# A change to a kernel

A Trainium2 kernel in Tile. Each change is traced through the code before it is run; then its result is given, and at the end why.

## The inputs

From the reference program:

~~~python
D_MODEL = 1024
BATCH = 1
SEQ = 256
DEPTH = 1
HEAD_DIM = 64
N_HEADS_MOBA = 8
N_HEADS_SB = 8
D_MOBA = N_HEADS_MOBA * HEAD_DIM
D_SB = N_HEADS_SB * HEAD_DIM
MOBA_BLOCK = 256
MOBA_TOP_K = 3
Q_CHUNK = 128
ROPE_THETA = 500000.0
ROPE_DIM = HEAD_DIM // 4
D_FF = 2816
FFN_RES = 0.5
EPS = 1e-6
D_IN = 3 * D_MOBA + 3 * D_SB + 2 * D_MODEL
NEG = -1e30
kernel_name = "hybrid_moba_stickbreaking_macaron"
_drawn_inputs = setup_inputs
def setup_inputs(seed: int = 0) -> dict:
    key = jax.random.key(seed)
    ks = jax.random.split(key, 18)
    def w(k, shape, fan_in):
        return jax.random.normal(k, shape, jnp.float32) * fan_in ** -0.5
    def gain(k):
        return 1.0 + 0.05 * jax.random.normal(k, (DEPTH, D_MODEL), jnp.float32)
    return {
        "x": jax.random.normal(ks[0], (BATCH, SEQ, D_MODEL), jnp.float32),
        "positions": jnp.broadcast_to(jnp.arange(SEQ, dtype=jnp.int32), (BATCH, SEQ)),
        "ffn1_norm": gain(ks[1]),
        "ffn1_w_gate": w(ks[2], (DEPTH, D_MODEL, D_FF), D_MODEL),
        "ffn1_w_up": w(ks[3], (DEPTH, D_MODEL, D_FF), D_MODEL),
        "ffn1_w_down": w(ks[4], (DEPTH, D_FF, D_MODEL), D_FF),
        "mix_norm": gain(ks[5]),
        "w_in": w(ks[6], (DEPTH, D_MODEL, D_IN), D_MODEL),
        "b_gate": 0.02 * jax.random.normal(ks[7], (DEPTH, 2 * D_MODEL), jnp.float32),
        "w_branch_moba": w(ks[8], (DEPTH, D_MOBA, D_MODEL), D_MOBA),
        "w_branch_sb": w(ks[9], (DEPTH, D_SB, D_MODEL), D_SB),
        "w_out": w(ks[10], (DEPTH, D_MODEL, D_MODEL), D_MODEL),
        "ffn2_norm": gain(ks[11]),
        "ffn2_w_gate": w(ks[12], (DEPTH, D_MODEL, D_FF), D_MODEL),
        "ffn2_w_up": w(ks[13], (DEPTH, D_MODEL, D_FF), D_MODEL),
        "ffn2_w_down": w(ks[14], (DEPTH, D_FF, D_MODEL), D_FF),
        "final_norm": 1.0 + 0.05 * jax.random.normal(ks[15], (D_MODEL,), jnp.float32),
    }
def setup_inputs(seed=0):
    import zlib
    import numpy as np
    out = dict(_drawn_inputs(seed))
    spreads = {}
    factors = {'b_gate': 8.0, 'ffn2_norm': 3.029}
    for name, (base, spread) in spreads.items():
        noise = np.random.default_rng([zlib.crc32(name.encode()), seed]).standard_normal(out[name].shape)
        drawn = base * np.exp(spread * noise) if base else spread * noise
        out[name] = __import__('jax').numpy.asarray(drawn.astype(out[name].dtype))
    for name, factor in factors.items():
        out[name] = (out[name] * factor).astype(out[name].dtype)
    return out
~~~

## The kernel

This version passes the check below.

~~~python
from contextlib import ExitStack
import concourse.bass as bass
import concourse.tile as tile
from concourse import mybir
from concourse.masks import make_identity
from concourse._compat import with_exitstack
F32 = mybir.dt.float32
F32R = mybir.dt.float32r
BF16 = mybir.dt.bfloat16
I32 = mybir.dt.int32
AF = mybir.ActivationFunctionType
ALU = mybir.AluOpType
AX = mybir.AxisListType
PSUM = bass.MemoryType.PSUM
P = 128
T = 256
D = 1024
FF = 2816
KD = D // P
FB = FF // 256
KF = FF // P
HD = 64
NH = 8
EPS = 1e-6
NEG = -1e30
CH = 2
N_TILES = 376
W_IN = FB * KD + 2 * KF
W_BR = W_IN + 10 * KD
W_OUT = W_BR + 16
W_FFN2 = W_OUT + 2 * KD
TAIL = 4
WB = 10
D_HIDDEN = 6
D_HIDDEN0 = 13
D_TURN = 10
D_READY = 7
D_NORM0 = 9
D_NORM = 4
D_MERGE = 8
D_FIRST = (0, 8)
D_RMS1 = 15
AHEAD0 = 4
N_WARM = 11
D_LANE = 11
D_MOBA = (7, 5, 7)
D_STICK = (7, 6, 6, 6)
AHEAD = 7
INV_FREQ = [
    float.fromhex(s)
    for s in (
        "0x1.0p+0", "0x1.8d275ep-3", "0x1.34119p-5", "0x1.ddee9cp-8",
        "0x1.72ba44p-10", "0x1.1f91fp-12", "0x1.be2188p-15", "0x1.5a0f4ep-17",
    )
]
def _inv_two_pi_pieces(n):
    from fractions import Fraction
    rest = 1 / Fraction(
        "6.283185307179586476925286766559005768394338798750211641949889184615632812572417997256"
    )
    out = []
    for _ in range(n):
        e = 0
        while rest * Fraction(2) ** e < 2048:
            e += 1
        piece = Fraction(int(rest * Fraction(2) ** e)) / Fraction(2) ** e
        out.append(float(piece))
        rest -= piece
    return out
TURNS = _inv_two_pi_pieces(5)
TWO_PI = 6.2831850
class Weave:
    def __init__(self):
        self.now = 0
        self.tasks = []
    def add(self, gen, delay=0, long=False):
        self.tasks.append([self.now + delay, gen, long])
    def begin(self, gen):
        self.add(gen, next(gen))
    def _step(self, task):
        try:
            d = next(task[1])
        except StopIteration:
            self.tasks.remove(task)
            return True
        task[0] = self.now + max(d, 1)
        return d > 0
    def tick(self):
        self.now += 1
        for task in sorted(self.tasks, key=lambda task: task[2]):
            if task[0] <= self.now and self._step(task) and task[2]:
                return
    def flush(self, long=False):
        while any(long or not task[2] for task in self.tasks):
            self.now += 1
            for task in list(self.tasks):
                if long or not task[2]:
                    self._step(task)
class Weights:
    def __init__(self, nc, pool, early, stream, gain, bufs, ahead):
        self.early = early
        self.nc, self.pool, self.stream, self.gain = nc, pool, stream, gain
        self.bufs, self.ahead = bufs, ahead
        self.loaded = self.ready = self.freed = self.at = 0
        self.raw, self.parts = {}, {}
    def load(self, n, tiles=0):
        n = min(n, N_TILES // CH)
        while self.loaded < n * CH + tiles:
            c, j = divmod(self.loaded, CH)
            if j == 0:
                nm = f"raw{c}"
                self.raw[c] = self.early(nm) if c < 6 else self.pool.tile([P, CH * 512], F32, name=nm, tag="raw", bufs=3)
            step = 1 if c < 4 else CH
            s = slice(j * 512, (j + step) * 512)
            self.nc.sync.dma_start(self.raw[c][:, s], self.stream[c, :, s])
            self.loaded += step
    def split(self):
        i = self.ready
        self.load(i // CH + 1)
        raw = self.raw[i // CH][:, i % CH * 512:i % CH * 512 + 512]
        hi = self.pool.tile([P, 512], F32R, name=f"wh{i}", tag="wh", bufs=self.bufs)
        lo = self.pool.tile([P, 512], F32R, name=f"wl{i}", tag="wl", bufs=self.bufs)
        g = self.gain(i)
        if g is None:
            self.nc.scalar.copy(hi, raw)
            self.nc.vector.tensor_sub(lo, raw, hi.bitcast(F32))
        else:
            self.nc.scalar.activation(hi, raw, AF.Copy, scale=g)
            self.nc.vector.scalar_tensor_tensor(lo, raw, g, hi.bitcast(F32), op0=ALU.mult, op1=ALU.subtract)
        self.parts[i] = hi, lo
        self.ready += 1
        if i % CH == CH - 1:
            del self.raw[i // CH]
            self.load(i // CH + 1 + 3)
    def pump(self):
        if self.ready < min(self.freed + self.bufs, self.at + self.ahead, N_TILES):
            self.split()
    def get(self, i):
        self.at = max(self.at, i)
        while self.ready <= i:
            assert self.ready < self.freed + self.bufs
            self.split()
        return self.parts[i]
    def done(self, i):
        assert i == self.freed
        self.freed += 1
        del self.parts[i]
@with_exitstack
def hybrid_layer_kernel(ctx, tc, x, xt, pos, gains, g_final, bgate, wstream, out):
    nc = tc.nc
    ctx.enter_context(tc.manual_schedule(engines={mybir.EngineType.PE, mybir.EngineType.SP}))
    ordered = ExitStack()
    ordered.enter_context(tc.manual_schedule())
    consts = ctx.enter_context(tc.tile_pool(name="consts", bufs=1))
    wpool = ctx.enter_context(tc.tile_pool(name="wpool", bufs=1))
    work = ctx.enter_context(tc.tile_pool(name="work", bufs=1))
    psum = ctx.enter_context(tc.tile_pool(name="psum", bufs=1, space=PSUM))
    def acc_bank(nm):
        return psum.tile([P, 512], F32, name=nm, tag="acc", bufs=3)
    def y_bank(nm):
        return psum.tile([P, 512], F32, name=nm, tag="y", bufs=1)
    def two_banks(nm):
        return psum.tile([P, 1024], F32, name=nm, tag="pr", bufs=2)
    def big(nm, dt=F32R):
        return work.tile([P, 1024], dt, name=nm, tag="big", bufs=24)
    def wide(nm, w=768):
        return work.tile([P, w], F32, name=nm, tag="f", bufs=4)
    def wide_r(nm):
        return work.tile([P, 768], F32R, name=nm, tag="r", bufs=4)
    def row512(nm):
        return work.tile([P, 512], F32, name=nm, tag="tok", bufs=4)
    h = [consts.tile([P, D], F32, name=f"h{t}") for t in range(2)]
    gk = consts.tile([P, 3 * KD], F32, name="gk")
    posi = consts.tile([P, 2], I32, name="posi")
    def gain(i):
        for n, (lo, hi) in enumerate(((0, FB * KD), (W_IN, W_BR), (W_FFN2, W_FFN2 + FB * KD))):
            if lo <= i < hi:
                k = n * KD + (i - lo) % KD
                return gk[:, k:k + 1]
        return None
    W = Weights(nc, wpool, lambda nm: big(nm, F32), wstream, gain, WB, AHEAD0)
    xin = [big(f"xin{j}", F32) for j in range(2)]
    def load_x(k0, k1):
        s = slice(k0 % 4 * T, k0 % 4 * T + (k1 - k0) * T)
        nc.sync.dma_start(xin[k0 // 4][:, s], xt[:, k0 * T:k1 * T])
    load_x(0, 1)
    nc.sync.dma_start(gk, gains)
    W.load(0, 1)
    load_x(1, 2)
    W.load(1)
    load_x(2, 4)
    W.load(2)
    load_x(4, 6)
    W.load(2, 1)
    load_x(6, 8)
    W.load(3)
    nc.sync.dma_start(h[0], x[0:P, :])
    W.load(6)
    nc.sync.dma_start(h[1], x[P:T, :])
    nc.sync.dma_start(posi, pos)
    nc.scalar.preload_act_table_set("silu_and_others")
    zeros = consts.tile([P, P], BF16, name="zeros")
    nc.vector.memset(zeros, 0.0)
    ident = consts.tile([P, P], F32, name="ident")
    make_identity(nc, ident)
    identb = consts.tile([P, P], BF16, name="identb")
    nc.gpsimd.tensor_copy(identb, ident)
    mask_a = consts.tile([P, 2, P], BF16, name="mask_a")
    nc.gpsimd.memset(mask_a, 0.0)
    mask_b = consts.tile([P, 2, P], BF16, name="mask_b")
    nc.gpsimd.memset(mask_b, 0.0)
    for j in range(2):
        nc.gpsimd.affine_select(out=mask_a[:, j, :], in_=mask_a[:, j, :], compare_op=ALU.is_ge, fill=NEG,
                                base=0, pattern=[[-1, P]], channel_multiplier=1)
        nc.gpsimd.affine_select(out=mask_b[:, j, :], in_=mask_b[:, j, :], compare_op=ALU.is_gt, fill=NEG,
                                base=0, pattern=[[1, P]], channel_multiplier=-1)
    ones_f = wide("ones_f", 256)
    nc.gpsimd.memset(ones_f, -1.0)
    nc.gpsimd.affine_select(out=ones_f[:, 0:P], in_=ones_f[:, 0:P], compare_op=ALU.is_ge, fill=0.0,
                            base=0, pattern=[[-1, P]], channel_multiplier=1)
    sums = consts.tile([P, 2 * P], F32R, name="sums")
    nc.gpsimd.tensor_copy(sums, ones_f)
    tri, ones = sums[:, 0:P], sums[:, P:2 * P]
    warm = y_bank("warm")
    def keep_warm(n):
        for _ in range(n):
            nc.tensor.matmul(warm.rearrange("p (a b) -> p a b", b=P), zeros, zeros.unsqueeze(1).to_broadcast([P, 4, P]),
                             start=True, stop=True)
    weave = Weave()
    marks = {}
    def mm3(o, ah, al, w, first, last):
        wh, wl = w
        nc.tensor.matmul(o, ah, wh, start=first, stop=False)
        nc.tensor.matmul(o, ah, wl, start=False, stop=False)
        nc.tensor.matmul(o, al, wh, start=False, stop=last)
    def unit(o, a, w, first, last):
        mm3(o, a[0], a[1], w, first, last)
        weave.tick()
        W.pump()
    def split(dst_h, dst_l, src, hi_engine=None, rest=nc.vector):
        (hi_engine or nc.scalar.copy)(dst_h, src)
        rest.tensor_sub(dst_l, src, dst_h.bitcast(F32))
    def square(t, ms, cols):
        junk = work.tile([P, D], BF16, name=f"sq_{ms.name}", tag="junk", bufs=1)
        nc.scalar.activation(junk[:, cols], h[t][:, cols], AF.Square, scale=1.0 / 32.0, accum_out=ms)
    def inv_rms(t, nm, r):
        v = consts.tile([P, 4], F32, name=f"v_{nm}{t}")
        m, half, e = v[:, 0:1], v[:, 1:2], v[:, 2:3]
        square(t, m, slice(0, D))
        yield 2
        nc.vector.tensor_scalar(m, m, EPS, None, op0=ALU.add)
        nc.vector.tensor_scalar(r.bitcast(I32), m.bitcast(I32), -0.5, 1597463007.0, op0=ALU.mult, op1=ALU.add)
        nc.gpsimd.tensor_scalar(half, m, -0.5, None, op0=ALU.mult)
        for _ in range(3):
            newton(nc.gpsimd, r, half, e)
    def newton(g, r, half, e):
        g.tensor_scalar(e, r, r, half, op0=ALU.mult, op1=ALU.mult)
        g.tensor_scalar(r, e, 1.5, r, op0=ALU.add, op1=ALU.mult)
    class Normed:
        def __init__(self, t, nm):
            self.t, self.nm = t, nm
            self.parts = big(f"{nm}h{t}"), big(f"{nm}l{t}")
            self.r = consts.tile([P, 1], F32, name=f"r_{nm}{t}")
        def half(self, c, src=None):
            s = slice(c * 512, c * 512 + 512)
            src = h[self.t][:, s] if src is None else src
            tp = two_banks(f"tp_{self.nm}{self.t}{c}")[:, 0:512]
            for k in range(4):
                nc.tensor.transpose(tp[:, k * P:(k + 1) * P], src[:, k * P:(k + 1) * P], ident)
            split(self.parts[0][:, s], self.parts[1][:, s], tp)
        def rms(self):
            weave.begin(inv_rms(self.t, self.nm, self.r))
        def blk(self, k):
            return [q[:, k * P:(k + 1) * P] for q in self.parts]
    class Given(Normed):
        made = [big(f"x{q}{j}") for j in range(2) for q in "hl"]
        def __init__(self, t):
            self.t, self.nm = t, "x"
            self.r = consts.tile([P, 1], F32, name=f"r_x{t}")
        @classmethod
        def split(cls, k0, k1):
            s = slice(k0 % 4 * T, k0 % 4 * T + (k1 - k0) * T)
            j = k0 // 4
            split(cls.made[2 * j][:, s], cls.made[2 * j + 1][:, s], xin[j][:, s])
        def blk(self, k):
            o = k % 4 * T + self.t * P
            return [q[:, o:o + P] for q in self.made[k // 4 * 2:k // 4 * 2 + 2]]
    def lagged(n, lag):
        for k in range(n + lag):
            if k < n:
                yield 0, k
            if k >= lag:
                yield 1, k - lag
    def ffn(base, xn, nm, on_half, lag, last=False):
        hts = []
        def hidden(b, t, bank, shs):
            sh = wide(f"sh_{nm}{b}_{t}", 512)
            silu = nc.scalar.activation(sh[:, 0:256], bank[:, 0:256], AF.Silu, scale=xn[t].r)
            prod = nc.vector.scalar_tensor_tensor(sh[:, 256:512], bank[:, 256:512], xn[t].r, sh[:, 0:256],
                                                  op0=ALU.mult, op1=ALU.mult)
            marks["silu"], marks["prod"] = silu.ins, prod.ins
            shs[t] = sh
        def later(f, *args):
            f(*args)
            return
            yield
        def transpose_hidden(b, shs):
            tp = two_banks(f"htp_{nm}{b}")
            for j in range(2):
                for t in range(2):
                    nc.tensor.transpose(tp[:, j * 256 + t * P:j * 256 + (t + 1) * P],
                                        shs[t][:, 256 + j * P:256 + (j + 1) * P], ident)
            s = slice(b % 2 * 512, b % 2 * 512 + 512)
            split(hts[b // 2][0][:, s], hts[b // 2][1][:, s], tp[:, 0:512])
            return
            yield
        for b in range(FB):
            if b % 2 == 0:
                hts.append((big(f"hth_{nm}{b}"), big(f"htl_{nm}{b}")))
            if b == 2:
                ordered.close()
                W.ahead = AHEAD
            banks = {}
            shs = [None, None]
            for t, k in lagged(KD, 2 if b else lag):
                if k == 0:
                    banks[t] = acc_bank(f"gu_{nm}{b}_{t}")
                i = base + b * KD + k
                unit(banks[t], xn[t].blk(k), W.get(i), k == 0, k == KD - 1)
                if t == 1:
                    W.done(i)
                if k == KD - 1:
                    weave.add(later(hidden, b, t, banks[t], shs), 0 if b else D_FIRST[t])
            weave.add(transpose_hidden(b, shs), D_HIDDEN if b else D_HIDDEN0)
        base += FB * KD
        banks = {}
        def out_bank(t, c):
            if (t, c) not in banks:
                if (t, c) != (1, 1):
                    banks[t, c] = acc_bank(f"dn_{nm}{t}{c}")
                else:
                    banks[t, c] = y_bank(f"dn_{nm}{t}{c}")
                    if last:
                        banks[t, c] = banks[t, c], two_banks(f"dn_{nm}{t}{c}b")
            return banks[t, c]
        def down(t, c, k, i, piece=None):
            o = k % 4 * 256 + t * P
            ht = [q[:, o:o + P] for q in hts[k // 4]]
            w = W.get(i)
            bank = out_bank(t, c)
            if (t, c) == (1, 1) and last:
                for j in range(2) if piece is None else (piece,):
                    mm3(bank[j][:, 0:256], *ht, [q[:, j * 256:j * 256 + 256] for q in w], k == 0, k == KF - 1)
                weave.tick()
                W.pump()
            else:
                unit(bank, ht, w, k == 0, k == KF - 1)
        def residual(t, c, piece=None):
            if piece is None:
                ps, s = banks[t, c][:, 0:512], slice(c * 512, c * 512 + 512)
            else:
                ps = banks[t, c][piece][:, 0:256]
                s = slice(c * 512 + piece * 256, c * 512 + piece * 256 + 256)
            nc.vector.scalar_tensor_tensor(h[t][:, s], ps, 0.5, h[t][:, s], op0=ALU.mult, op1=ALU.add)
        head = KF - TAIL
        for k in range(head):
            for c in range(2):
                for t in range(2):
                    down(t, c, k, base + 2 * k + c)
                W.done(base + 2 * k + c)
        weave.flush()
        if last:
            ordered.enter_context(tc.manual_schedule())
        for t in range(2):
            for c in range(2):
                pieces = (0, 1) if last and (t, c) == (1, 1) else (None,)
                for piece in pieces:
                    for k in range(head, KF):
                        i = base + 2 * head + c * TAIL + k - head
                        down(t, c, k, i, piece)
                        if t == 1 and piece in (None, 1):
                            W.done(i)
                    residual(t, c, piece)
                    on_half(t, c, piece)
    xn = [Given(t) for t in range(2)]
    keep_warm(N_WARM)
    Given.split(0, 1)
    W.split()
    Given.split(1, 2)
    W.split()
    Given.split(2, 4)
    W.split()
    def start():
        yield 1
        Given.split(4, 6)
        yield 1
        Given.split(6, 8)
        yield 1
        xn[0].rms()
        yield D_RMS1
        xn[1].rms()
    weave.add(start(), 1)
    cos = consts.tile([P, 2, 16], F32, name="cos")
    sin = consts.tile([P, 2, 16], F32, name="sin")
    def rope_tables():
        g = nc.vector
        pf = consts.tile([P, 2], F32, name="pf")
        with tc.issue_after(marks["prod"]):
            g.tensor_copy(pf, posi)
        ang = consts.tile([P, 8, 2], F32, name="ang")
        for i in range(8):
            g.tensor_scalar(ang[:, i, :], pf, INV_FREQ[i], None, op0=ALU.mult)
        yield 1
        ang2 = ang.rearrange("p i t -> p (i t)")
        ah = consts.tile([P, 16], F32R, name="ah")
        g.tensor_copy(ah, ang2)
        parts = consts.tile([P, 2, 16], F32, name="aparts")
        yield 1
        g.tensor_copy(parts[:, 0, :], ah.bitcast(F32))
        g.tensor_sub(parts[:, 1, :], ang2, ah.bitcast(F32))
        parts2 = parts.rearrange("p a b -> p (a b)")
        pr = consts.tile([P, 5, 32], F32, name="pr")
        yield 1
        for i, c in enumerate(TURNS):
            g.tensor_scalar(pr[:, i, :], parts2, c, None, op0=ALU.mult)
        pr2 = pr.rearrange("p a b -> p (a b)")
        rnd = consts.tile([P, 160], F32, name="rnd")
        yield 1
        for magic in (1.5 * 2.0 ** 34, 1.5 * 2.0 ** 23):
            g.tensor_scalar(rnd, pr2, magic, -magic, op0=ALU.add, op1=ALU.add)
            yield 1
            g.tensor_sub(pr2, pr2, rnd)
            yield 1
        f = consts.tile([P, 2, 16], F32, name="turns")
        f2 = f.rearrange("p a b -> p (a b)")
        g.tensor_add(f2, pr[:, 4, :], pr[:, 3, :])
        for i in (2, 1, 0):
            yield 1
            g.tensor_add(f2, f2, pr[:, i, :])
        sc = consts.tile([P, 2, 16], F32, name="sc_turns")
        yield 1
        g.tensor_add(sc[:, 0, :], f[:, 1, :], f[:, 0, :])
        yield 1
        g.tensor_scalar(sc[:, 1, :], sc[:, 0, :], 0.25, None, op0=ALU.add)
        sc2 = sc.rearrange("p a b -> p (a b)")
        magic = 1.5 * 2.0 ** 23
        yield 1
        g.tensor_scalar(rnd[:, 0:32], sc2, magic, -magic, op0=ALU.add, op1=ALU.add)
        yield 1
        g.tensor_sub(sc2, sc2, rnd[:, 0:32])
        trig = consts.tile([P, 2, 8, 2], F32, name="trig")
        yield 2
        nc.scalar.activation(trig.rearrange("p a i t -> p (a i t)"), sc2, AF.Sin, scale=TWO_PI)
        yield 2
        for t in range(2):
            for half in range(2):
                s = slice(half * 8, half * 8 + 8)
                g.tensor_copy(cos[:, t, s], trig[:, 1, :, t])
                g.tensor_scalar(sin[:, t, s], trig[:, 0, :, t], 1.0 if half else -1.0, None, op0=ALU.mult)
    weave.add(rope_tables(), 100)
    un = [None, None]
    def next_norm(dst, nm):
        def on_half(t, c, piece=None):
            def go():
                if dst[t] is None:
                    dst[t] = Normed(t, nm)
                dst[t].half(c)
                if c == 1:
                    dst[t].rms()
                return
                yield
            weave.add(go(), D_NORM if c else D_NORM0)
        return on_half
    ffn(0, xn, "f1", next_norm(un, "u"), 2)
    with tc.issue_after(marks["silu"]):
        nc.scalar.preload_act_table_set("natural_log_exp_and_others")
    rq = [consts.tile([P, 1], F32, name=f"rq{t}") for t in range(2)]
    def project(bi, evac):
        banks = {}
        for t, k in lagged(KD, KD if bi == 0 else 2):
            if k == 0:
                banks[t] = acc_bank(f"in{bi}_{t}")
                if bi == 0 and t == 1:
                    weave.flush()
            i = W_IN + bi * KD + k
            unit(banks[t], un[t].blk(k), W.get(i), k == 0, k == KD - 1)
            if t == 1:
                W.done(i)
            if k == KD - 1:
                evac(t, banks[t])
    def rotate(dst, t):
        d3 = dst.rearrange("p (h d) -> p h d", d=HD)
        t1 = work.tile([P, NH, 16], F32, name=f"t1_{dst.name}", tag="rot1", bufs=2)
        t2 = work.tile([P, NH, 16], F32, name=f"t2_{dst.name}", tag="rot2", bufs=2)
        g = nc.gpsimd
        g.tensor_mul(t1, d3[:, :, 0:16], cos[:, t, :].unsqueeze(1).to_broadcast([P, NH, 16]))
        g.tensor_mul(t2[:, :, 0:8], d3[:, :, 8:16], sin[:, t, 0:8].unsqueeze(1).to_broadcast([P, NH, 8]))
        g.tensor_mul(t2[:, :, 8:16], d3[:, :, 0:8], sin[:, t, 8:16].unsqueeze(1).to_broadcast([P, NH, 8]))
        marks["rot"] = g.tensor_add(d3[:, :, 0:16], t1, t2).ins
    def heads(b0, nm, res, rotary, diagonal):
        for j, which in enumerate("qk"):
            src = {}
            def evac(t, ps, j=j, which=which, src=src):
                dst = row512(f"{which}{nm}{t}")
                if j == 0:
                    if nm == "a":
                        nc.gpsimd.tensor_scalar(rq[t], un[t].r, 0.125, None, op0=ALU.mult)
                    nc.scalar.activation(dst, ps, AF.Copy, scale=rq[t])
                else:
                    nc.scalar.activation(dst, ps, AF.Copy, scale=un[t].r)
                if rotary:
                    rotate(dst, t)
                src[t] = dst
            def turn(which=which, src=src):
                tp = two_banks(f"{which}tp{nm}")
                for pr in range(4):
                    for t in range(2):
                        nc.tensor.transpose(tp[:, pr * 256 + t * P:pr * 256 + (t + 1) * P], src[t][:, pr * P:(pr + 1) * P], ident)
                if which != diagonal:
                    parts = big(f"{which}Th{nm}"), big(f"{which}Tl{nm}")
                    for c in range(2):
                        s = slice(c * 512, c * 512 + 512)
                        split(parts[0][:, s], parts[1][:, s], tp[:, s])
                    ready = [[q[:, pr * 256:(pr + 1) * 256] for q in parts] for pr in range(4)]
                else:
                    tp4 = tp.rearrange("p (c t) -> p c t", t=256)
                    for c in range(2):
                        for j in range(2):
                            rows = slice(j * HD, j * HD + HD)
                            dst = [q[rows].rearrange("p (c j t) -> p c j t", c=2, j=2)[:, :, j, :] for q in res["bd"][c]]
                            split(dst[0], dst[1], tp4[rows, c * 2:c * 2 + 2, :])
                    ready = [[q[:, pr % 2 * 512:pr % 2 * 512 + 512] for q in res["bd"][pr // 2]] for pr in range(4)]
                yield D_READY
                res[which] = ready
            if which == diagonal:
                res["bd"] = [(big(f"bdh{nm}{c}"), big(f"bdl{nm}{c}")) for c in range(2)]
                for c in range(2):
                    for q in res["bd"][c]:
                        for half in range(2):
                            q5 = q[half * HD:(half + 1) * HD].rearrange("p (c j t) -> p c j t", c=2, j=2)
                            nc.gpsimd.memset(q5[:, :, 1 - half, :].bitcast(F32), 0.0)
            project(b0 + j, evac)
            weave.add(turn(), D_TURN)
        vs = big(f"vh{nm}"), big(f"vl{nm}")
        def evac_v(t, ps):
            s = slice(t * 512, t * 512 + 512)
            nc.scalar.activation(vs[0][:, s], ps, AF.Copy, scale=un[t].r)
            nc.vector.scalar_tensor_tensor(vs[1][:, s], ps, un[t].r, vs[0][:, s].bitcast(F32),
                                           op0=ALU.mult, op1=ALU.subtract)
            if t == 1:
                res["v"] = [[q[:, s * 512:(s + 1) * 512] for q in vs] for s in range(2)]
        project(b0 + 2, evac_v)
    def pass3(o, a, b, first, last):
        for i, (p, q) in enumerate(((0, 0), (0, 1), (1, 0))):
            nc.tensor.matmul(o, a[p], b[q], start=first and i == 0, stop=last and i == 2, skip_group_check=True)
    def two(ap, w):
        return ap.rearrange("p (j w) -> p j w", w=w)
    def values(pr, v, w0, w1, y, nm):
        ps = y_bank(f"y_{nm}{pr}")
        ps2 = two(ps, 256)
        pc = slice(pr * P, pr * P + P)
        pass3(ps2, [q[:, pc] for q in v[0]], w0, True, False)
        pass3(ps2[:, :, 128:256], [q[:, pc] for q in v[1]], w1, False, True)
        cs = slice(pr * 256, pr * 256 + 256)
        for j in range(2):
            rows = slice(j * HD, j * HD + HD)
            split(y[0][rows, cs], y[1][rows, cs], ps[rows, j * 256:j * 256 + 256])
    def moba_pair(pr, a, y):
        while "q" not in a or "k" not in a:
            yield 0
        q, k = a["q"][pr], a["k"][pr]
        S = two_banks(f"S{pr}")
        pass3(S[:, 0:512], [e[:, 128:256] for e in q], k, True, False)
        nc.tensor.matmul(two(S[:, 0:512], 256)[:, :, 128:256], identb, mask_a, start=False, stop=True, skip_group_check=True)
        pass3(two(S[:, 512:768], 128), [e[:, 0:128] for e in q], [two(e, 256)[:, :, 0:128] for e in k], True, False)
        nc.tensor.matmul(two(S[:, 512:768], 128), identb, mask_a, start=False, stop=True, skip_group_check=True)
        st = consts.tile([P, 12], F32, name=f"st{pr}")
        nc.vector.reduce_max(st[:, 0:2], two(S[:, 0:512], 256), axis=AX.X, negate=True)
        nc.vector.reduce_max(st[:, 2:4], two(S[:, 512:768], 128), axis=AX.X, negate=True)
        p = wide(f"p{pr}")
        pieces = [slice(0, 256), slice(256, 512), slice(512, 640), slice(640, 768)]
        for i, s in enumerate(pieces):
            nc.scalar.activation(p[:, s], S[:, s], AF.Exp, bias=st[:, i:i + 1], accum_out=st[:, 4 + i:5 + i])
        yield D_MOBA[0]
        nc.vector.reciprocal(st[:, 8:12], st[:, 4:8])
        for i, s in enumerate(pieces):
            nc.vector.tensor_scalar(p[:, s], p[:, s], st[:, 8 + i:9 + i], None, op0=ALU.mult)
        yield D_MOBA[1]
        tp = two_banks(f"ptp{pr}")
        for i, o in enumerate((512, 0, 128, 640, 256, 384)):
            nc.tensor.transpose(tp[:, i * P:(i + 1) * P], p[:, o:o + P], ident)
        ph, pl = wide_r(f"ph{pr}"), wide_r(f"pl{pr}")
        split(ph, pl, tp[:, 0:768])
        yield D_MOBA[2]
        while "v" not in a:
            yield 0
        w = [two(e, 384) for e in (ph, pl)]
        values(pr, a["v"], [e[:, :, 0:256] for e in w], [e[:, :, 256:384] for e in w], y, "a")
    def stick_pair(pr, b, y):
        while "q" not in b or "k" not in b:
            yield 0
        q, k = b["q"][pr], b["k"][pr]
        z = two_banks(f"z{pr}")
        z0, z1 = two(z[:, 0:512], 256), two(z[:, 512:768], 128)
        pass3(z[:, 0:512], [e[:, 0:128] for e in k], q, True, False)
        nc.tensor.matmul(z0[:, :, 0:128], identb, mask_b, start=False, stop=False, skip_group_check=True)
        pass3(z1, [e[:, 128:256] for e in k], [two(e, 256)[:, :, 128:256] for e in q], True, False)
        nc.tensor.matmul(z1, identb, mask_b, start=False, stop=False, skip_group_check=True)
        zz = z[:, 0:768]
        e = wide(f"e{pr}")
        nc.scalar.activation(e, zz, AF.Abs)
        nc.scalar.activation(e, e, AF.Exp, scale=-1.0)
        nc.scalar.activation(e, e, AF.Ln, bias=1.0)
        yield D_STICK[0]
        sp = wide(f"sp{pr}")
        nc.vector.scalar_tensor_tensor(sp, zz, 0.0, e, op0=ALU.max, op1=ALU.add)
        sh, sl = wide_r(f"sh{pr}"), wide_r(f"sl{pr}")
        split(sh, sl, sp, nc.vector.tensor_copy)
        yield D_STICK[1]
        for i, s in enumerate((sh, sl)):
            s1 = two(s[:, 512:768], 128)
            nc.tensor.matmul(z[:, 0:512], tri, s[:, 0:512], start=False, stop=False, skip_group_check=True)
            nc.tensor.matmul(z1, tri, s1, start=False, stop=i == 1, skip_group_check=True)
            nc.tensor.matmul(z0[:, :, 128:256], ones, s1, start=False, stop=i == 1, skip_group_check=True)
        w = wide(f"w{pr}")
        marks["exp"] = nc.scalar.activation(w, zz, AF.Exp).ins
        yield D_STICK[2]
        wh, wl = wide_r(f"wwh{pr}"), wide_r(f"wwl{pr}")
        split(wh, wl, w, nc.vector.tensor_copy)
        yield D_STICK[3]
        while "v" not in b:
            yield 0
        values(pr, b["v"], [two(e[:, 0:512], 256) for e in (wh, wl)], [two(e[:, 512:768], 128) for e in (wh, wl)], y, "b")
    a, b, ys = {}, {}, {}
    def lane(j):
        while "q" not in a or "k" not in a:
            yield 0
        if j:
            yield D_LANE
        for pr in (j, j + 2):
            if "a" not in ys:
                ys["a"] = big("yah"), big("yal")
            yield from moba_pair(pr, a, ys["a"])
            yield 1
        for pr in (j, j + 2):
            if "b" not in ys:
                ys["b"] = big("ybh"), big("ybl")
            yield from stick_pair(pr, b, ys["b"])
            yield 1
    weave.add(lane(0), 36, long=True)
    weave.add(lane(1), 42, long=True)
    heads(0, "a", a, True, "k")
    heads(3, "b", b, False, "q")
    gates = {}
    for gi in range(4):
        bg = work.tile([P, 512], F32, name=f"bg{gi}", tag="bg", bufs=2)
        src = bgate[gi * 512:(gi + 1) * 512]
        with tc.issue_after(marks["rot"]):
            nc.gpsimd.dma_start(bg, bass.AP(tensor=src.tensor, offset=src.offset, ap=[[0, P], [1, 512]]))
        def evac_g(t, ps, gi=gi, bg=bg):
            if gi % 2 == 0:
                gates[gi // 2, t] = big(f"gate{gi}_{t}", F32)
            g = gates[gi // 2, t][:, gi % 2 * 512:gi % 2 * 512 + 512]
            nc.vector.scalar_tensor_tensor(g, ps, un[t].r, bg, op0=ALU.mult, op1=ALU.add)
        project(6 + gi, evac_g)
    merged = {(t, c): row512(f"m{t}{c}") for t in range(2) for c in range(2)}
    def yk(y, k, t):
        return [q[:, k * 256 + t * P:k * 256 + (t + 1) * P] for q in y]
    def gate_half(br, t, c):
        return gates[br, t][:, c * 512:c * 512 + 512]
    for c in range(2):
        banks = {}
        for t, k in lagged(4, 2):
            if k == 0:
                banks[t] = acc_bank(f"ba{t}{c}")
            i = W_BR + c * 4 + k
            unit(banks[t], yk(ys["a"], k, t), W.get(i), k == 0, k == 3)
            if t == 1:
                W.done(i)
        if c == 0:
            weave.flush(long=True)
            with tc.issue_after(marks["exp"]):
                for br in range(2):
                    for t in range(2):
                        nc.scalar.activation(gates[br, t], gates[br, t], AF.Sigmoid)
        for t in range(2):
            nc.vector.tensor_mul(merged[t, c], banks[t], gate_half(0, t, c))
    mn = [None, None]
    def merge(t, c, ps):
        mb = wide(f"mb{t}{c}", 512)
        nc.vector.tensor_mul(mb, ps, gate_half(1, t, c))
        nc.vector.tensor_add(merged[t, c], merged[t, c], mb)
        def go():
            if mn[t] is None:
                mn[t] = Normed(t, "m")
            mn[t].half(c, merged[t, c])
            return
            yield
        weave.add(go(), D_MERGE)
    for t in range(2):
        for c in range(2):
            ps = acc_bank(f"bb{t}{c}")
            for k in range(4):
                i = W_BR + 8 + c * 4 + k
                unit(ps, yk(ys["b"], k, t), W.get(i), k == 0, k == 3)
                if t == 1:
                    W.done(i)
            merge(t, c, ps)
    zn = [None, None]
    on_half = next_norm(zn, "z")
    for c in range(2):
        s = slice(c * 512, c * 512 + 512)
        for t in range(2):
            if (t, c) == (1, 0):
                weave.flush()
            ps = acc_bank(f"wo{t}{c}")
            for k in range(KD):
                i = W_OUT + c * KD + k
                unit(ps, mn[t].blk(k), W.get(i), k == 0, k == KD - 1)
                if t == 1:
                    W.done(i)
            nc.vector.tensor_add(h[t][:, s], ps, h[t][:, s])
            on_half(t, c)
    gB = big("gB", F32)
    with tc.issue_after(marks["rot"]):
        nc.gpsimd.dma_start(gB, bass.AP(tensor=g_final.tensor, offset=g_final.offset, ap=[[0, P], [1, D]]))
    fin = {}
    def finish(t, c, piece):
        if c == 0:
            fin[t] = (consts.tile([P, 8], F32, name=f"fin{t}"), big(f"hg{t}", F32), [])
            if t == 0:
                nc.scalar.preload_act_table_set("natural_log_exp_and_others")
        st, hg, done = fin[t]
        cols = slice(c * 512, c * 512 + 512) if piece is None else slice(c * 512 + piece * 256, c * 512 + piece * 256 + 256)
        n = len(done)
        done.append(cols)
        square(t, st[:, n:n + 1], cols)
        part, m, e, r = st[:, 4:5], st[:, 5:6], st[:, 6:7], st[:, 7:8]
        if cols.stop < D:
            return
        if n == 1:
            nc.vector.tensor_scalar(part, st[:, 0:1], EPS, None, op0=ALU.add)
        else:
            nc.vector.tensor_scalar(part, st[:, 0:1], st[:, 1:2], EPS, op0=ALU.add, op1=ALU.add)
        for s in done:
            nc.vector.tensor_mul(hg[:, s], h[t][:, s], gB[:, s])
        nc.scalar.activation(r, st[:, n:n + 1], AF.Ln, bias=part)
        nc.scalar.activation(r, r, AF.Exp, scale=-0.5)
        nc.vector.tensor_scalar(m, st[:, n:n + 1], part, -0.5, op0=ALU.add, op1=ALU.mult)
        newton(nc.vector, r, m, e)
        rows = slice(t * P, (t + 1) * P)
        o = [row512(f"o{t}{i}") for i in range(2)]
        nc.vector.tensor_scalar(o[0], hg[:, 0:512], r, None, op0=ALU.mult)
        nc.scalar.activation(o[1], hg[:, 512:1024], AF.Copy, scale=r)
        nc.sync.dma_start(out[rows, 0:512], o[0])
        nc.scalar.dma_start(out[rows, 512:1024], o[1])
    ffn(W_FFN2, zn, "f2", finish, KD, last=True)
    ordered.close()
def kernel(**inputs):
    import numpy as np
    import concourse.bacc as bacc
    from concourse.bass_utils import run_bass_kernel_spmd
    a = {k: np.asarray(v) for k, v in inputs.items()}
    def tiles(w, c0, c1):
        return [w[k * P:(k + 1) * P, c0:c1] for k in range(w.shape[0] // P)]
    def ffn_tiles(n):
        g, u, d = a[f"ffn{n}_w_gate"][0], a[f"ffn{n}_w_up"][0], a[f"ffn{n}_w_down"][0]
        res = []
        for b in range(FB):
            c0, c1 = b * 256, (b + 1) * 256
            res += [np.concatenate(z, axis=1) for z in zip(tiles(g, c0, c1), tiles(u, c0, c1))]
        halves = [tiles(d, 0, 512), tiles(d, 512, 1024)]
        for k in range(KF - TAIL):
            res += [halves[0][k], halves[1][k]]
        return res + halves[0][KF - TAIL:] + halves[1][KF - TAIL:]
    st = ffn_tiles(1)
    for b in range(10):
        st += tiles(a["w_in"][0], b * 512, (b + 1) * 512)
    wa, wb, wo = (a[n][0] for n in ("w_branch_moba", "w_branch_sb", "w_out"))
    for w in (wa, wb, wo):
        st += tiles(w, 0, 512) + tiles(w, 512, 1024)
    st += ffn_tiles(2)
    assert len(st) == N_TILES
    stream = np.ascontiguousarray(
        np.stack(st).reshape(N_TILES // CH, CH, P, 512).transpose(0, 2, 1, 3).reshape(N_TILES // CH, P, CH * 512))
    gains = np.ascontiguousarray(
        np.concatenate([a[n][0].reshape(KD, P) for n in ("ffn1_norm", "mix_norm", "ffn2_norm")]).T)
    arrays = {
        "x": np.ascontiguousarray(a["x"][0]),
        "xt": np.ascontiguousarray(a["x"][0].reshape(T, KD, P).transpose(2, 1, 0).reshape(P, KD * T)),
        "pos": np.ascontiguousarray(a["positions"][0].reshape(2, P).T),
        "gains": gains,
        "g_final": np.ascontiguousarray(a["final_norm"]),
        "bgate": np.ascontiguousarray(a["b_gate"][0]),
        "wstream": stream,
    }
    nc = bacc.Bacc("TRN2", target_bir_lowering=False, num_devices=1)
    aps = {n: nc.dram_tensor(f"in_{n}", v.shape, mybir.dt.from_np(v.dtype), kind="ExternalInput").ap()
           for n, v in arrays.items()}
    out = nc.dram_tensor("out_0", (T, D), F32, kind="ExternalOutput").ap()
    with tile.TileContext(nc) as tc:
        hybrid_layer_kernel(tc, *aps.values(), out)
    r = run_bass_kernel_spmd(nc, [{f"in_{n}": v for n, v in arrays.items()}], core_ids=[0])
    return r.results[0]["out_0"].reshape(1, T, D)
~~~

## The check

Each version is built for the chip and then run in the instruction-level simulator with its race detector on. The run must end, and the outputs must be finite and agree with the reference within bounds. A version can fail by a data race, a semaphore race, a deadlock, NaN or inf, wrong values, a read of memory that it has not written, or a refusal by the build. The simulator fills memory that was never written with NaN and refuses most reads of bytes that still belong to an earlier tile. Tile gives a tile its slot at its first write; tiles of one tag take their slots in the order in which the code first writes them, while other ready work may be reordered; a deadlock over slots is found when the kernel is built. The race detector takes semaphore waits and drains, with what follows from them, as order. Queue order serves between TensorE's matmuls and transposes, except in the row-tile case below; on another engine it does not order a compute instruction's write after an earlier compute instruction's read, whatever the distance. It also counts as data races, when nothing orders them, two engines on one PSUM bank and 32-partition quadrant, reads included; two matmuls from different row tiles of one tiling mode into one bank and quadrant; and two Pool instructions in which different Q7 cores both read or both write the same 16 partitions, the cores being counted from each operand's start partition. A wait on an engine's compute instruction covers its earlier compute instructions. Most reads of SBUF or PSUM bytes last written under another tensor's name are refused, padding included.

## Change 1, to the kernel above

~~~diff
--- before.py
+++ after.py
@@ -193,7 +193,7 @@
     load_x(4, 6)
     W.load(2, 1)
     load_x(6, 8)
-    W.load(3)
+    W.load(4)
     nc.sync.dma_start(h[0], x[0:P, :])
     W.load(6)
     nc.sync.dma_start(h[1], x[P:T, :])
@@ -395,7 +395,7 @@
         Given.split(4, 6)
         yield 1
         Given.split(6, 8)
-        yield 1
+        yield 5
         xn[0].rms()
         yield D_RMS1
         xn[1].rms()
~~~

### Trace

1. Hunks in order.
 - `W.load(3)` → `W.load(4)` ahead of `nc.sync.dma_start(h[0], x[0:P, :])`. This touches the SP queue order, the weight stream's chunk 3, and the tag `big` slots used by `early`.
 - In `start()`, the `yield 1` after `Given.split(6, 8)` becomes `yield 5`. This touches the ticks at which `xn[0].rms()` and `xn[1].rms()` are written out, hence the writers of `r_x0`, `r_x1`, the `v_x*` tiles and the `junk` tile.

2. First hunk, run by hand. `W.load(0, 1)` leaves `loaded` = 1, `W.load(1)` 2, `W.load(2)` 4, and `W.load(2, 1)` 5 (raw2, first half). Now `W.load(4)` runs while 5 < 8: raw2 second half, then raw3 as two halves, since `step = 1 if c < 4 else CH`. `W.load(6)` then runs 8 → 12 with step 2. Every index is loaded exactly once.

3. Does the order of first writes under `big` change? Before: xin0, raw0, raw1, xin1, raw2, raw3, raw4, raw5. After: the same, because `h[0]` is a `consts` tile and only swaps place with raw3's two DMAs. No slot is added and no tile grows. `h[0]` arrives later, and its first reader is `square(0, ...)`, which reads bytes written by an already traced DMA, so Tile supplies the wait. This hunk is harmless.

4. Second hunk: at which tick does each part of `start()` run? Nothing ticks before `ffn`, as `keep_warm`, `Given.split` and `W.split` never call `weave.tick`. So `weave.add(start(), 1)` sets time 1 at `now` = 0, and each `unit` ticks once after its matmuls.
 - Tick 1: first `yield 1`, time 2.
 - Tick 2: `Given.split(4, 6)`, time 3.
 - Tick 3: `Given.split(6, 8)`, then `yield 5` by `task[0] = self.now + max(d, 1)`, time 8 (formerly 4).
 - Tick 8: `xn[0].rms()`; `weave.begin` runs `square` and takes the `yield 2`, so the rest of `inv_rms(0)` is at tick 10. `yield D_RMS1` gives 8 + 15 = 23.
 - Tick 23: `xn[1].rms()` runs `square`; its remainder, including the first write of `r_x1` by `nc.vector.tensor_scalar(r.bitcast(I32), ...)`, is at tick 25.

5. When do the readers of `r` run? Block 0 uses `lagged(KD, 2)`, as `ffn(0, xn, "f1", ..., 2)` passes lag 2. The order is (0,0), (0,1), (0,2), (1,0), (0,3), (1,1), (0,4), (1,2), (0,5), (1,3), (0,6), (1,4), (0,7), (1,5), (1,6), (1,7): 16 units. (0,7) is unit 13, (1,7) is unit 16.
 - t = 0: `weave.add(later(hidden, ...), D_FIRST[0])` with delay 0 at `now` = 13. It runs at tick 14. `r_x0` is written at tick 10, so token tile 0 stays in order.
 - t = 1: added at `now` = 16 with `D_FIRST = (0, 8)`, time 24. It runs at tick 24, during block 1 (ticks 17 to 32).

6. Does `hidden(0, 1)` at tick 24 find `r_x1` written? The lines are `nc.scalar.activation(sh[:, 0:256], bank[:, 0:256], AF.Silu, scale=xn[t].r)` and the `scalar_tensor_tensor` with `xn[t].r`. The only writers of `r_x1` are in `inv_rms(1)` after its `yield 2`, at tick 25. In the earlier version that was tick 4 + 15 + 2 = 21, three ticks ahead of the reader. Now the reader is traced one tick before the writer.

7. Can anything rescue the order? `tick` steps only tasks whose time has come, so tick 24 cannot run the task due at 25. No `weave.flush()` falls in blocks 0 or 1; the first is after the `down` head loop. `ordered.close()` comes at b = 2, tick 32, so at tick 24 all engines still follow written order. Even under free scheduling, Tile derives dependencies from traced accesses: a read traced first has no producer to wait for, and the later write would be held behind the read. `r_x1` is its own `consts` tile with no earlier write, so the bytes read hold nothing under that name.

8. Remaining places. `transpose_hidden` for block 0 is due at 16 + 13 = 29, after both `hidden` calls. Block 1's `hidden` calls come later than tick 25, and `rope_tables` starts at 100. The `junk` tile, with one buffer, is reused at tick 23, well after tick 8, in ACT order with Tile's waits. No further fault appears.

9. Weighing: the load reorder is sound. The delay pushes the first write of `r_x1` to tick 25, while `hidden` for token tile 1 reads it at tick 24. This holds on every schedule and comes early in the kernel. NaN would follow from the same read, but the unwritten read itself is met first, whether at build or in the simulator. The forecast is a read of memory never written.

Verdict before the run: it reads memory that it has not written, or goes out of bounds (chance of passing: 3 in 100).

### Result

The version read memory that it had not written, or went out of bounds.

~~~text
RuntimeError: Attempt to read data for sbuf tensor r_x1_139 (id: 30) accessed memory that's uninitialized
~~~

## Trying a fix

Step 6 of the trace found this fault: the message's `r_x1_139` is the tile `r_x1`, read by `hidden` at tick 24 and first written at tick 25. The repair moves that reader past the writer through `D_FIRST[1]`, so both delayed `rms` calls keep their new ticks.

~~~diff
--- before.py
+++ after.py
@@ -39,5 +39,5 @@
 D_NORM = 4
 D_MERGE = 8
-D_FIRST = (0, 8)
+D_FIRST = (0, 10)
 D_RMS1 = 15
 AHEAD0 = 4
~~~

`hidden(0, 1)` now runs at tick 16 + 10 = 26, after the write of `r_x1` at 25 and before `transpose_hidden` at 29. Bank `gu_f10_1` is still released in the code before block 2 reuses its slot after tick 32, and `sh_f10_1` keeps its place ahead of block 1's first such tile at tick 30. Token tile 0 is unaffected. The margin is one tick, but ticks are fixed by the code, so a pass is likely. Chance of passing: 95 in 100.

The patched version passed the check.

The pass confirms the order of read and write: `hidden(0, 1)` at tick 26 follows the write at 25, and both hunks of the change stay. The patch cures the fault; it was not run on a chip. It gives up two of the five ticks between that `hidden` and `transpose_hidden` at 29. `D_RMS1` = 13 or less would also serve, by the count of ticks.

## Why change 1 failed

The rule that decides the case comes from Tile: accesses are ordered as they are traced, so a read traced before the first write has no producer to wait for. Here trace order is tick order, one tick per `unit`, and a change of a delay can change it.

A chip would be harmed: the code issues the read with no earlier write, so leftover bytes would scale half the tokens of hidden block 0 (not run).

The trace in hindsight. The forecast was right. Step 6 decided it, and steps 4 and 5 supply both counts; these recount the same. The message bears out step 9 on the unwritten read and NaN: the refusal came first. The failing run stopped before its outputs were compared, so it could not show that the `W.load(4)` reorder leaves them right. The patched version keeps that reorder and passed, which agrees with steps 2 and 3, though no run shows the hunk by itself.

To carry over. When a delay in a tick-driven emitter like `start()` is lengthened, add up the ticks of every later write on that chain, the generator's own yields included, and compare them with the tick at which each reader is emitted. Where the two ticks are equal, the order of the tasks in the list decides among tasks with the same `long` flag.
